# A change to a kernel

A Trainium2 kernel in Tile. Each change is traced through the code before it is run; then its result is given, and at the end why.

## The inputs

From the reference program:

~~~python
D_MODEL = 1024
BATCH = 1
SEQ = 512
DEPTH = 1
MIX_WIDTH = D_MODEL
CONV_WIDTH = MIX_WIDTH // 2
CONV_GROUPS = 8
CONV_K = 3
RET_WIDTH = MIX_WIDTH - CONV_WIDTH
RET_HEADS = 4
RET_HEAD_DIM = RET_WIDTH // RET_HEADS
RET_CHUNK = 128
ROPE_BASE = 10000.0
D_FF = 4 * D_MODEL
NORM_EPS = 1e-6
IN_COLS = 3 * CONV_WIDTH + 4 * RET_WIDTH
HEAD_DIM = 64
N_FOX_HEADS = 8
N_DSA_HEADS = 8
N_IDX_HEADS = 4
IDX_DIM = 64
TOPK_MAX = 256
Q_BLOCK = 128
N_BUCKETS = 32
MAX_DISTANCE = 128
D_FF_2 = 4 * D_MODEL
EPS = 1e-6
FOX_W = N_FOX_HEADS * HEAD_DIM
DSA_W = N_DSA_HEADS * HEAD_DIM
SPLIT_SIZES = [
    FOX_W, FOX_W, FOX_W,
    N_FOX_HEADS,
    DSA_W, DSA_W, DSA_W,
    N_IDX_HEADS * IDX_DIM,
    IDX_DIM,
    N_IDX_HEADS,
    D_MODEL, D_MODEL,
]
D_IN = int(sum(SPLIT_SIZES))
SPLIT_POINTS = [int(v) for v in np.cumsum(SPLIT_SIZES)[:-1]]
_drawn_inputs = setup_inputs
def setup_inputs(seed=0):
    out = dict(first_inputs(seed))
    for name, value in second_inputs(seed + 1).items():
        if name != "x":
            out[name + "_2"] = value
    return out
def setup_inputs(seed=0):
    import zlib
    import numpy as np
    out = dict(_drawn_inputs(seed))
    spreads = {}
    factors = {'ret_norm_g': 2.887,
     'g_norm1_2': 5.156,
     'b_forget_2': 7.234,
     'g_norm2_2': 3.928,
     'g_final_2': 2.906}
    for name, (base, spread) in spreads.items():
        noise = np.random.default_rng([zlib.crc32(name.encode()), seed]).standard_normal(out[name].shape)
        drawn = base * np.exp(spread * noise) if base else spread * noise
        out[name] = __import__('jax').numpy.asarray(drawn.astype(out[name].dtype))
    for name, factor in factors.items():
        out[name] = (out[name] * factor).astype(out[name].dtype)
    return out
~~~

## The kernel

This version passes the check below. Parts that the changes do not touch are left out, as marked.

~~~python
import numpy as np
import concourse.bass as bass
from concourse import mybir
F32 = mybir.dt.float32
F32R = mybir.dt.float32r
AF = mybir.ActivationFunctionType
OP = mybir.AluOpType
AX = mybir.AxisListType
S = 512
D = 1024
NT = S // 128
KT = D // 128
EPS = 1e-6
NEG = -1.0e30
LOWEST = -3.0e38
N_OUT = (1, S, D)
LAG = 3
WARM = 10
RATE = (0.55, 0.8)
VECS = [("norm1_g", 8), ("conv_w", 12), ("conv_norm_g", 4), ("norm2_g", 8), ("final_norm_g", 8),
        ("g_norm1_2", 8), ("g_norm2_2", 8), ("b_ada_2", 48)]
VOFF, _o = {}, 0
# ... lines 23 to 25 left out
NV = _o
def weight_groups():
    g = []
    def full(key, w, c0, n, r0=0):
        for j in range(n):
            g.append(((key, j), w, r0, 8, c0 + 256 * j, 256))
# ... lines 32 to 36 left out
        for key, c0 in (("cc", 512), ("ch", 1024), ("cb", 0)):
# ... lines 38 to 58 left out
    for up, down in (((0, 1), 0), ((2,), 1), ((3,), 2), ((), 3)):
        for c in up:
            full("m%d" % c, "w_mlp1_2", 1024 * c, 4)
        for hf in range(2):
            for kk in range(2):
                g.append((("o%d" % down, 2 * hf + kk), "w_mlp2_2", 1024 * down + 512 * kk, 4, 512 * hf, 512))
    return g
GROUPS = weight_groups()
GIDX = {k[0]: j for j, k in enumerate(GROUPS)}
def laid_out(inp):
# ... lines 69 to 75 left out
    out.update(k)
    w = np.empty((len(GROUPS), 128, 2048), np.float32)
    for j, (_, name, r0, nk, c0, nc_) in enumerate(GROUPS):
        w[j] = f[name][r0:r0 + 128 * nk, c0:c0 + nc_].reshape(nk, 128, nc_).transpose(1, 0, 2).reshape(128, 2048)
    out["wts"] = w
# ... lines 81 to 114 left out
def dap(ap, off, dims):
    return bass.AP(tensor=ap.tensor, offset=ap.offset + off, ap=dims)
class Kern:
    def __init__(self, nc, tc, I, out, dbg=None):
        self.nc, self.tc, self.I, self.out, self.dbg = nc, tc, I, out, dbg
        self.gdma, self.gsplit = {}, {}
        self.y, self.qkv, self.gates = {}, {}, {}
        self.pend = self.wait = None
        self.banks = []
    def S8(self, shape, dt=F32, name="s8t"):
        return self.s8.tile(shape, dt, tag="s8", name=name)
    def act(self, nk, dt, name):
        aps = []
        for t0 in range(0, nk, 4):
            t = self.S8([128, min(4, nk - t0), S], dt, name)
            aps += [t[:, j, :] for j in range(min(4, nk - t0))]
        return aps
    def W5(self, name, dt=F32, n=S):
        return self.wk.tile([128, n], dt, tag="w5", name=name)
    def X4(self, name, n=D):
        return self.wk.tile([128, n], F32, tag="x4", bufs=3, name=name)
    def P(self, tag, name):
        return self.ps.tile([128, S], F32, tag=tag, bufs={"M": 3, "A": 2, "B": 2, "C": 1}[tag], name=name)
    def small(self, n, name):
        return self.sm.tile([128, n], F32, tag="sm", name=name)
    def dump(self, name, aps):
        if self.dbg is None or name not in self.dbg:
            return
        for j, ap in enumerate(aps):
            self.nc.gpsimd.dma_start(self.dbg[name][j], ap if ap.dtype == F32 else ap.bitcast(F32))
    def col(self, name, j=0, n=1):
        o = VOFF[name] + j
        return self.V[:, o:o + n]
    def wdma(self, j):
        if j >= len(GROUPS) or j in self.gdma:
            return
        nk, ncol = GROUPS[j][3], GROUPS[j][5]
        if GROUPS[j][0] == ("qi", 0):
            raw = self.S8([128, nk, ncol], F32, "raw")
        else:
            raw = self.wp.tile([128, nk, ncol], F32, tag="raw", bufs=2, name="raw")
        self.nc.sync.dma_start(raw, self.I["wts"][j].rearrange("p (k c) -> p k c", k=nk))
        self.gdma[j] = raw
    def wsplit(self, j, part, parts=2, by_k=False):
        if j >= len(GROUPS):
            return
        nc = self.nc
        self.wdma(j)
        raw = self.gdma[j]
        nk, ncol = GROUPS[j][3], GROUPS[j][5]
        if j not in self.gsplit:
            if GROUPS[j][0] in (("rq", 0), ("qi", 0), ("m0", 0), ("m0", 1)):
                hi, lo = (self.S8([128, nk, ncol], F32R, "wqi") for _ in range(2))
            else:
                hi = self.wp.tile([128, nk, ncol], F32R, tag="whi", bufs=2, name="whi")
                lo = self.wp.tile([128, nk, ncol], F32R, tag="wlo", bufs=2, name="wlo")
            self.gsplit[j] = (hi, lo, set())
        hi, lo, done = self.gsplit[j]
        if (part, parts) in done:
            return
        done.add((part, parts))
        if by_k:
            ks = slice(part * nk // parts, (part + 1) * nk // parts)
            a, b, c = raw[:, ks, :], hi[:, ks, :], lo[:, ks, :]
        else:
            cs = slice(part * ncol // parts, (part + 1) * ncol // parts)
            a, b, c = raw[:, :, cs], hi[:, :, cs], lo[:, :, cs]
        if GROUPS[j][0][0] == "o3":
            g = self.gB[:, 0, GROUPS[j][4] + cs.start:GROUPS[j][4] + cs.stop]
            nc.vector.tensor_tensor(a, a, g.unsqueeze(1).to_broadcast([128, nk, cs.stop - cs.start]), op=OP.mult)
        nc.scalar.activation(b, a, AF.Copy)
        nc.vector.tensor_tensor(c, a, b.bitcast(F32), op=OP.subtract)
    def group(self, key):
        j = GIDX[key]
        for p in range(2):
            if j not in self.gsplit or len(self.gsplit[j][2]) < 2:
                self.wsplit(j, p)
        self.wdma(j + 1)
        return self.gsplit[j][0], self.gsplit[j][1]
    def mm3(self, ps, lh, ll, rh, rl, start, stop):
        mm = self.nc.tensor.matmul
        mm(ps, lh, rh, start=start, stop=False)
        mm(ps, lh, rl, start=False, stop=False)
        mm(ps, ll, rh, start=False, stop=stop)
    def tiles_T(self, cols, xh, xl, ts=slice(0, S), ks=None, part=(True, True), pss=None):
        nk = cols[0][0].shape[1]
        ks = list(range(nk)) if ks is None else ks
        n = ts.stop - ts.start
        if pss is None:
            pss = [self.P(self.banks.pop(0) if self.banks else "M" if j < 3 else "C", "mmps")[:, :n]
                   for j in range(len(cols))]
        for k in ks:
            for ps, (hi, lo, m) in zip(pss, cols):
                cs = slice(m * 128, (m + 1) * 128)
                self.mm3(ps, hi[:, k, cs], lo[:, k, cs], xh[k][:, ts], xl[k][:, ts],
                         part[0] and k == ks[0], part[1] and k == ks[-1])
        return pss
    def tile_N(self, ps, hi, lo, i, xh, xl, k0=0, nk=8, start=True, stop=True):
        mm = self.nc.tensor.matmul
        ts = slice(i * 128, (i + 1) * 128)
        for k in range(nk):
            mm(ps, xh[k0 + k][:, ts], hi[:, k, :], start=start and k == 0, stop=False)
            mm(ps, xl[k0 + k][:, ts], hi[:, k, :], start=False, stop=False)
            mm(ps, xh[k0 + k][:, ts], lo[:, k, :], start=False, stop=stop and k == nk - 1)
    def units_T(self, key, xh, xl, evac, m0=0):
        j = GIDX[key]
        nm = GROUPS[j][5] // 128
        def make(m):
            def mm():
                hi, lo = self.group(key)
                ps, = self.tiles_T([(hi, lo, m)], xh, xl)
                return lambda: evac(m0 + m, ps)
            return mm, [(j + 1, p) for p in range(2) if m == p * (nm // 2)], nm == 4
        return [make(m) for m in range(nm)]
    def units_N(self, key, xh, xl, evac):
        j = GIDX[key]
        def make(b):
            def mm():
                hi, lo = self.group(key)
                ps = self.P("M", "mmps")
                for t in range(2):
                    self.tile_N(ps[:, 256 * t:256 * t + 256], hi, lo, 2 * b + t, xh, xl)
                return lambda: evac(b, ps)
            return mm, [(j + 1, b)], False
        return [make(b) for b in range(2)]
    def later(self, f=None):
        if self.wait:
            self.wait()
        self.wait = f
    def flush(self):
        if self.pend:
            self.pend()
            self.pend = None
    def unit(self, u, front=None, fill=None, chain=None):
        if front:
            front()
        ev = u[0]()
        if chain:
            chain.chain_a()
        for j, p in u[1]:
            if p or chain:
                self.wsplit(j, p)
        if chain:
            chain.chain_b()
        self.flush()
        for j, p in u[1]:
            self.wsplit(j, p)
        if fill:
            fill()
        self.pend = ev
    def rstd(self, dst, ss, n, width, bias=EPS):
        ms = self.small(width, "ms")
        if isinstance(bias, float):
            self.nc.vector.tensor_scalar(ms, ss, 1.0 / n, bias, op0=OP.mult, op1=OP.add)
        else:
            self.nc.vector.scalar_tensor_tensor(ms, ss, 1.0 / n, bias, op0=OP.mult, op1=OP.add)
        self.nc.gpsimd.tensor_tensor(dst, ms, self.mhalf[:, :width], op=OP.pow)
    def colsum(self, ps1, sq, i):
        self.nc.tensor.matmul(ps1, sq[:, i * 128:(i + 1) * 128], self.ones[:, 0:1], start=True, stop=True)
    def hilo(self, hi, lo, src, scale=None):
        nc = self.nc
        if scale is None:
            nc.scalar.activation(hi, src, AF.Copy)
            nc.vector.tensor_tensor(lo, src, hi.bitcast(F32), op=OP.subtract)
        else:
            nc.scalar.mul(hi, src, scale)
            nc.vector.scalar_tensor_tensor(lo, src, scale, hi.bitcast(F32), op0=OP.mult, op1=OP.subtract)
    def bcast_cols(self, cols, tag, name):
        ps = self.P(tag, name)
        for i in range(cols.shape[1]):
            self.nc.tensor.transpose(ps[:, i * 128:(i + 1) * 128], cols[:, i:i + 1].to_broadcast([128, 128]),
                                     self.ident)
        return ps[:, :128 * cols.shape[1]]
    def norm_apply(self, items):
        nc = self.nc
        last = None
        for hi, lo, src, g, rB, shift in items:
            t = self.W5("na")[:, :src.shape[1]]
            nc.vector.scalar_tensor_tensor(t, src, g, rB, op0=OP.mult, op1=OP.mult)
            nc.scalar.activation(hi, t, AF.Identity, bias=shift)
            if last:
                last()
            last = lambda t=t, hi=hi, lo=lo, shift=shift: nc.vector.scalar_tensor_tensor(
                lo, t, shift, hi.bitcast(F32), op0=OP.add, op1=OP.subtract)
        last()
    def start(self):
        nc, I, cp = self.nc, self.I, self.cp
        self.ones = cp.tile([128, 128], F32, name="ones")
        nc.vector.memset(self.ones, 1.0)
        self.mhalf = cp.tile([128, 16], F32, name="mhalf")
        nc.vector.memset(self.mhalf, -0.5)
        warm = self.small(1, "warm")
        nc.scalar.activation(warm, self.ones[:, 0:1], AF.Tanh)
        if WARM:
            ps = self.P("A", "wu")
            for _ in range(WARM):
                nc.tensor.matmul(ps[:, :128], self.ones, self.ones, start=True, stop=True)
        C = cp.tile([128, NV + 258], F32, name="C")
        nc.gpsimd.dma_start(C, I["consts"])
        self.V, self.ident = C[:, :NV], C[:, NV:NV + 128]
        self.mask, self.ind = C[:, NV + 128:NV + 256], C[:, NV + 256:NV + 258]
        self.ht = [self.S8([128, 4, S], F32, "hT") for _ in range(2)]
        self.h = [self.ht[k // 4][:, k % 4, :] for k in range(KT)]
        raw, parts = [], []
        for g in range(2):
            raw.append(self.wp.tile([128, 8, 256], F32, tag="raw", bufs=2, name="raw"))
            parts.append(I["wts"][g].rearrange("p (k c) -> p k c", k=8))
            self.gdma[g] = raw[g]
        chunks = ((0, 1), (1, 2), (2, 4), (4, 6), (6, 8))
        for a, b in chunks:
            nc.sync.dma_start(raw[0][:, a:b, :], parts[0][:, a:b, :])
            nc.sync.dma_start(self.ht[a // 4][:, a % 4:a % 4 + b - a, :], I["x_t"][:, a:b, :])
            nc.sync.dma_start(raw[1][:, a:b, :], parts[1][:, a:b, :])
        self.rope = self.S8([128, 2, S], F32, "rope")
        nc.sync.dma_start(self.rope, I["k_rope"].rearrange("p (a s) -> p a s", a=2))
        ssq = self.W5("ssq1")
        uh, ul = self.act(KT, F32R, "uh"), self.act(KT, F32R, "ul")
        self.uh, self.ul = uh, ul
        pss = [self.P("MMMC"[j], "mmps") for j in range(4)]
        def square(k):
            if k == 0:
                nc.scalar.activation(ssq, self.h[k], AF.Square)
            else:
                sq = self.W5("sq1")
                nc.scalar.activation(sq, self.h[k], AF.Square)
                self.later(lambda: nc.vector.tensor_tensor(ssq, sq, ssq, op=OP.add))
        for a, b in chunks:
            for k in range(a, b):
                self.hilo(uh[k], ul[k], self.h[k], self.col("norm1_g", k))
                for g in range(2):
                    if k == a:
                        self.wsplit(g, a // (b - a), KT // (b - a), by_k=True)
                    hi, lo = self.gsplit[g][:2]
                    self.tiles_T([(hi, lo, 0), (hi, lo, 1)], uh, ul, ks=[k], part=(k == 0, k == 7),
                                 pss=pss[2 * g:2 * g + 2])
                    if (k, g) == (KT - 1, 0):
                        for q in range(KT - 1 - LAG, KT):
                            square(q)
                        self.later()
                        for p in range(2):
                            self.wsplit(2, p)
# ... lines 356 to 360 left out
    def stats1(self, ssq):
        nc, cp = self.nc, self.cp
        self.rs, self.rsh = cp.tile([128, 4], F32, name="rs1"), cp.tile([128, 4], F32, name="rsh1")
        ps = self.P("A", "st1")
        for i in range(NT):
            self.colsum(ps[:, i:i + 1], ssq, i)
        self.rstd(self.rs, ps[:, 0:4], D, 4)
        nc.vector.tensor_scalar(self.rsh, self.rs, 0.5, None, op0=OP.mult)
    def spread_rstd1(self):
        nc = self.nc
        pb = self.bcast_cols(self.rs, "A", "rB")
        self.rB, self.rBB = self.W5("rB"), self.W5("rBB")
        for a in range(2):
            nc.vector.tensor_tensor(self.rope[:, a, :], pb, self.rope[:, a, :], op=OP.mult)
        nc.scalar.copy(self.rB, pb)
        nc.vector.tensor_tensor(self.rBB, self.rB, self.rB, op=OP.mult)
# ... lines 377 to 386 left out
        def late_loads():
            nc.gpsimd.dma_start(self.dec, self.I["k_dec"].rearrange("p (h s) -> p h s", h=4))
            rg["b"] = self.W5("rgb")
            nc.gpsimd.dma_start(rg["b"], dap(self.I["ret_norm_g"], 0, [[0, 128], [1, S]]))
        def ev_rope(dst):
            def ev(m, ps):
                t1, t2 = self.W5("rp1"), self.W5("rp2")
                nc.scalar.copy(t2[0:64], ps[64:128])
                nc.scalar.copy(t2[64:128], ps[0:64])
                nc.vector.tensor_tensor(t1, ps, cosT, op=OP.mult)
                nc.vector.tensor_tensor(t2, t2, sinT, op=OP.mult)
                nc.vector.tensor_tensor(dst[m], t1, t2, op=OP.add)
            return ev
        def ev_v(g):
            def ev(b, ps):
                for t in range(2):
                    i = 2 * b + t
                    nc.scalar.mul(self.rv[:, i, g * 256:(g + 1) * 256], ps[:, 256 * t:256 * t + 256],
                                  self.rs[:, i:i + 1])
            return ev
        def ev_g(g):
            def ev(b, ps):
                cs = slice(g * 256, (g + 1) * 256)
                for t in range(2):
                    i = 2 * b + t
                    p = ps[:, 256 * t:256 * t + 256]
                    w = self.W5("th", n=256)
                    nc.scalar.activation(w, p, AF.Tanh, scale=self.rsh[:, i:i + 1])
                    nc.vector.scalar_tensor_tensor(w, w, 1.0, p, op0=OP.add, op1=OP.mult)
                    nc.vector.scalar_tensor_tensor(self.G[:, i, cs], w, self.rsh[:, i:i + 1], rg["b"][:, cs],
                                                   op0=OP.mult, op1=OP.mult)
            return ev
        def ev_cc(j, ps):
            t = self.W5("cp", n=S + 2)
            nc.vector.memset(t[:, 0:2], 0.0)
            nc.vector.tensor_tensor(t[:, 2:], ps, self.rBB, op=OP.mult)
            prod[j] = t
        def ev_ch(j, ps):
            t = prod.pop(j)
            nc.vector.tensor_tensor(t[:, 2:], ps, t[:, 2:], op=OP.mult)
            c = self.W5("cv")
            nc.vector.tensor_scalar(c, t[:, 0:S], self.col("conv_w", j), None, op0=OP.mult)
            nc.vector.scalar_tensor_tensor(c, t[:, 1:S + 1], self.col("conv_w", 4 + j), c, op0=OP.mult, op1=OP.add)
            nc.vector.scalar_tensor_tensor(c, t[:, 2:S + 2], self.col("conv_w", 8 + j), c, op0=OP.mult, op1=OP.add)
            nc.vector.tensor_tensor(c, c, self.rB, op=OP.mult)
            cv[j] = c
        csq = {}
        def ev_cb(j, ps):
            y = cv[j]
            nc.vector.tensor_tensor(y, ps, y, op=OP.mult)
            csq[j] = self.W5("csq")
            nc.scalar.activation(csq[j], y, AF.Square)
# ... lines 439 to 499 left out
        for key, ev in (("rv", ev_v), ("rg", ev_g)):
# ... lines 501 to 506 left out
        def plan(g, *slots):
            for n in slots:
                side.setdefault(n, []).append(lambda: next(g))
# ... lines 510 to 532 left out
    def ada_start(self):
        self.cB = self.X4("cB")
        self.nc.gpsimd.dma_start(self.cB, dap(self.I["c_2"], 0, [[0, 128], [1, D]]))
        self.adac = self.cp.tile([128, 48], F32, name="adacc")
        self.adaj = 0
        self.adaw = {}
    def ada_load(self, j):
        if j < 48:
            self.adaw[j] = self.X4("adaw")
            self.nc.gpsimd.dma_start(self.adaw[j], self.I["w_ada_t"][j])
# ... lines 543 to 555 left out
    def ada_end(self):
        nc = self.nc
        self.ada = self.cp.tile([128, 48], F32, name="ada")
        nc.vector.tensor_tensor(self.ada, self.adac, self.col("b_ada_2", 0, 48), op=OP.add)
        self.cg1 = self.cp.tile([128, 8], F32, name="cg1")
# ... lines 561 to 563 left out
        self.cg2 = self.cp.tile([128, 8], F32, name="cg2")
        nc.vector.scalar_tensor_tensor(self.cg2, self.ada[:, 32:40], 1.0, self.col("g_norm2_2", 0, 8),
                                       op0=OP.add, op1=OP.mult)
        self.gh = self.cp.tile([128, 8], F32, name="gh")
# ... lines 568 to 573 left out
        def ev(m, ps):
            h = self.h[m]
            nc.vector.tensor_tensor(h, ps, h, op=OP.add)
            self.hilo(self.u2h[m], self.u2l[m], h, self.col("norm2_g", m))
            if m == 0:
                nc.scalar.activation(self.ssq, h, AF.Square)
            else:
                sq = self.W5("sq")
                nc.scalar.activation(sq, h, AF.Square)
                nc.vector.tensor_tensor(self.ssq, sq, self.ssq, op=OP.add)
# ... lines 584 to 611 left out
    def l1_rstd2(self):
        nc = self.nc
        self.r2B = self.W5("r2B")
        ps = self.P("A", "r2ps")
        nc.tensor.matmul(ps, self.ones, self.ssq, start=True, stop=True)
        t = self.W5("r2t")
        nc.vector.tensor_scalar(t, ps, 1.0 / D, EPS, op0=OP.mult, op1=OP.add)
        nc.vector.reciprocal(self.r2B, t)
    def up_evac(self, hh, hl, by=None):
        nc = self.nc
        def ev(m, ps, ts=slice(0, S)):
            r = self.W5("relu")[:, :ts.stop - ts.start]
            if by is None:
                nc.scalar.activation(r, ps, AF.Relu)
                nc.vector.tensor_tensor(r, r, r, op=OP.mult)
            else:
                nc.vector.scalar_tensor_tensor(r, ps, 0.0, by, op0=OP.max, op1=OP.mult)
                nc.vector.scalar_tensor_tensor(r, ps, 0.0, r, op0=OP.max, op1=OP.mult)
            nc.scalar.activation(hh[m][:, ts], r, AF.Copy)
            nc.vector.tensor_tensor(hl[m][:, ts], r, hh[m].bitcast(F32)[:, ts], op=OP.subtract)
        return ev
    def mlp_up(self, key, c, uh, ul, store, skip=0, by=None):
        if c not in store:
            store[c] = (self.act(8, F32R, "hdh"), self.act(8, F32R, "hdl"))
        ev = self.up_evac(*store[c], by=by)
        return [u for g in range(skip, 4) for u in self.units_T((key % c, g), uh, ul, ev, 2 * g)]
    def l1_down(self, c, store, acc):
        nc = self.nc
        hh, hl = store[c]
        def ev(m, ps, ts=slice(0, S)):
            h = self.h[m]
            if c == 0:
                nc.scalar.copy(acc[m], ps)
            elif c == 1:
                nc.vector.tensor_tensor(acc[m], ps, acc[m], op=OP.add)
            elif c == 2:
                nc.vector.tensor_tensor(acc[m], ps, acc[m], op=OP.add)
                nc.vector.tensor_tensor(acc[m], acc[m], self.r2B, op=OP.mult)
                nc.vector.tensor_tensor(h, acc[m], h, op=OP.add)
            else:
                nc.vector.tensor_tensor(h, ps, h, op=OP.add)
                self.squares(m, h)
# ... lines 654 to 657 left out
    def squares(self, m, h):
        nc = self.nc
        t = self.X4("sqn").rearrange("p (w c) -> p w c", w=2) if m else None
        d = t if m else self.sqs
        nc.scalar.activation(d[:, 0], h, AF.Square)
        nc.scalar.activation(d[:, 1], h, AF.Square, scale=self.col("final_norm_g", m))
        if m:
            self.later(lambda: nc.vector.tensor_tensor(self.sqs, t, self.sqs, op=OP.add))
# ... lines 666 to 698 left out
    def boundary(self):
# ... lines 700 to 703 left out
        TS = [slice(0, 256), slice(256, 512)]
        fg = self.col("final_norm_g", 0, 8)
        pss, r1, rf, pb = {}, {}, {}, {}
        def mm(m, th):
            hi, lo = self.gsplit[GIDX["dn3", m // 2]][:2]
            if th == 0:
                pss[m] = self.P("M" if m < 7 else "C", "mmps")
            self.tiles_T([(hi, lo, m % 2)], hh, hl, TS[th], pss=[pss[m][:, TS[th]]])
        def ev(m, th):
            ts = TS[th]
            sq = self.W5("sqh").rearrange("p (w c) -> p w c", w=2)
            h = self.h[m][:, ts]
            nc.vector.tensor_tensor(h, pss[m][:, ts], h, op=OP.add)
            nc.scalar.activation(sq[:, 0], h, AF.Square)
            nc.scalar.activation(sq[:, 1], h, AF.Square, scale=fg[:, m:m + 1])
            self.later(lambda: nc.vector.tensor_tensor(self.sqs[:, :, ts], sq, self.sqs[:, :, ts], op=OP.add))
        def stats(th):
            ps = self.P("A", "bst")
            for w in range(2):
                for i in range(2):
                    self.colsum(ps[:, 2 * w + i:2 * w + i + 1], self.sqs[:, w], 2 * th + i)
            em = self.small(2, "em")
            rf[th] = self.cp.tile([128, 2], F32, name="rf%d" % th)
            r1[th] = self.small(2, "r1")
            nc.vector.tensor_scalar(em, ps[:, 0:2], EPS / D, EPS * EPS, op0=OP.mult, op1=OP.add)
            self.rstd(r1[th], ps[:, 2:4], D, 2, bias=em)
            self.rstd(rf[th], ps[:, 0:2], D, 2)
        def spread(th):
            pb[th] = self.bcast_cols(r1[th], "B", "r1B")
        def apply(th, ks):
            ts = TS[th]
            self.norm_apply([(uh[k][:, ts], ul[k][:, ts], self.h[k][:, ts], self.cg1[:, k:k + 1], pb[th],
                              self.ada[:, k:k + 1]) for k in ks])
        def split(key):
            for p in range(2):
                self.wsplit(GIDX[key], p)
# ... lines 740 to 768 left out
        self.qi, self.kk = qi[:, 0:2], qi[:, 2]
        self.sf = self.W5("sf")
        def first_evac(th, pss):
            nc.scalar.copy(self.sf[:, TS[th]], pss[0])
            for m in range(2):
                nc.scalar.copy(self.qi[:, m, TS[th]], pss[1 + m])
# ... lines 775 to 784 left out
        def rest():
            first_evac(1, p1)
            nc.vector.tensor_copy(self.kk[0:64], self.sf[0:64])
            nc.vector.tensor_copy(self.kk[64:128], self.sf[0:64])
# ... lines 789 to 805 left out
    def l2_small_load(self):
        nc = self.nc
        t = self.S8([128, 2, 8, 128], F32R, "shi")
        self.shi, self.slo = t[:, 0], t[:, 1]
        r = self.X4("sraw").rearrange("p (k c) -> p k c", k=8)
        nc.gpsimd.dma_start(r, self.I["wsmall"])
        nc.scalar.activation(self.shi, r, AF.Copy)
        nc.vector.tensor_tensor(self.slo, r, self.shi.bitcast(F32), op=OP.subtract)
    def l2_forget(self):
# ... lines 815 to 817 left out
        R = slice(96, 104)
# ... lines 819 to 835 left out
        self.wi = self.l2.tile([128, NT, 4], F32, tag="wi", name="wi")
# ... lines 837 to 841 left out
        self.Ft = self.l2.tile([128, NT, 8], F32, tag="Ft", name="Ft")
        nc.vector.tensor_copy(self.Ft, pF.rearrange("p (i c) -> p i c", i=NT)[:, :, 96:104])
        yield
    def bias_load(self):
        nc, I = self.nc, self.I
        self.rb = self.l2.tile([32, 8], F32, tag="rb", name="rb")
        nc.gpsimd.dma_start(self.rb, I["rel_bias_2"])
        self.oh = self.X4("oh", n=640)
        nc.gpsimd.dma_start(self.oh[0:32], I["k_onehot"])
        self.bf = self.l2.tile([128, 1], F32, tag="bf", name="bf")
        nc.gpsimd.dma_start(self.bf[96:104], dap(I["b_forget_2"], 0, [[1, 8], [1, 1]]))
    def bias_table(self):
        nc = self.nc
        t = self.X4("rbt", n=640)
        for c0, n in ((0, 512), (512, 128)):
            p = self.P("A", "rbp")
            nc.tensor.matmul(p[0:8, :n], self.rb, self.oh[0:32, c0:c0 + n], start=True, stop=True)
            nc.vector.tensor_copy(t[0:8, c0:c0 + n], p[0:8, :n])
        nc.gpsimd.dma_start(self.bd, t[0:8])
    def l2_select(self):
        nc = self.nc
        self.sel = self.S8([128, 3, S], F32, "sel")
        for i in (3, 2, 1):
            W = 128 * (i + 1)
            isc = self.W5("isc")
            for hd in range(4):
                R = slice(64 * (hd % 2), 64 * (hd % 2) + 64)
# ... lines 869 to 882 left out
            for r in range(16):
                m8 = self.sm.tile([128, 8], F32, tag="m8", bufs=2, name="m8")
# ... lines 885 to 898 left out
        def evq(m, ps):
            nc.scalar.mul(q[m], ps, 0.125)
        def evk(m, ps):
            nc.scalar.copy(k[m], ps)
        def evv(g):
            return lambda b, ps: nc.scalar.copy(v[:, 2 * b:2 * b + 2, g * 256:(g + 1) * 256],
                                                ps.rearrange("p (t c) -> p t c", t=2))
# ... lines 906 to 912 left out
    def gate_units(self, kind):
        g = self.gates[kind] = self.act(KT, F32, "g" + kind)
        ev = lambda m, ps: self.nc.scalar.activation(g[m], ps, AF.Tanh, scale=0.5)
        return [u for j in range(4) for u in self.units_T(("g" + kind, j), self.uh, self.ul, ev, 2 * j)]
    def yacts(self, kind):
        self.y[kind] = (self.act(4, F32R, "y%sh" % kind), self.act(4, F32R, "y%sl" % kind))
# ... lines 919 to 924 left out
        def ev_bf(m, ps):
            g = self.gates["f"][m]
            nc.vector.scalar_tensor_tensor(g, g, 1.0, ps, op0=OP.add, op1=OP.mult)
# ... lines 928 to 931 left out
        at = Attention(self)
# ... lines 933 to 942 left out
            def front(n=n, tick=tick):
                if n in (1, 4):
                    step(fg, 1)
                if tick:
                    at.front()
# ... lines 948 to 970 left out
        def ev(m, ps):
            t = self.W5("br")
            nc.vector.scalar_tensor_tensor(t, self.gates["d"][m], 1.0, ps, op0=OP.add, op1=OP.mult)
            nc.vector.tensor_tensor(t, t, self.gates["f"][m], op=OP.add)
            self.hilo(self.mh[m], self.ml[m], t)
# ... lines 976 to 982 left out
    def l2_wout(self):
        nc = self.nc
        self.sqc = self.W5("sqc")
        TS = [slice(0, 256), slice(256, 512)]
        pss, r, pb = {}, {}, {}
        def ev(m, ps):
            x = self.x2[m]
            nc.vector.scalar_tensor_tensor(x, ps, self.gh[:, m:m + 1], x, op0=OP.mult, op1=OP.add)
            if m == 0:
                nc.scalar.activation(self.sqc, x, AF.Square)
            else:
                s = self.W5("sq2")
                nc.scalar.activation(s, x, AF.Square)
                self.later(lambda: nc.vector.tensor_tensor(self.sqc, s, self.sqc, op=OP.add))
        def evh(m, th):
            ts = TS[th]
            x = self.x2[m][:, ts]
            q = self.W5("sqh")[:, :256]
            nc.vector.scalar_tensor_tensor(x, pss[m][:, ts], self.gh[:, m:m + 1], x, op0=OP.mult, op1=OP.add)
            nc.scalar.activation(q, x, AF.Square)
            self.later(lambda: nc.vector.tensor_tensor(self.sqc[:, ts], q, self.sqc[:, ts], op=OP.add))
        def mm(m, th):
            hi, lo = self.gsplit[GIDX["wo2", m // 2]][:2]
            if th == 0:
                pss[m] = self.P("M" if m < 7 else "C", "mmps")
            self.tiles_T([(hi, lo, m % 2)], self.mh, self.ml, TS[th], pss=[pss[m][:, TS[th]]])
        def stats(th):
            ps = self.P("A", "nst")
            for i in range(2):
                self.colsum(ps[:, i:i + 1], self.sqc, 2 * th + i)
            r[th] = self.small(2, "r22")
            self.rstd(r[th], ps[:, 0:2], D, 2)
        def spread(th):
            pb[th] = self.bcast_cols(r[th], "B", "r2Bp")
        def apply(th, ks):
            ts = TS[th]
            self.norm_apply([(uh[k][:, ts], ul[k][:, ts], self.x2[k][:, ts], self.cg2[:, k:k + 1], pb[th],
                              self.ada[:, 24 + k:25 + k]) for k in ks])
        def split(key):
            for p in range(2):
                self.wsplit(GIDX[key], p)
        g = self.group(("wo2", 0))
        cols = [(g[0], g[1], 0), (g[0], g[1], 1)]
        p0 = self.tiles_T(cols, self.mh, self.ml, ks=[0, 1, 2, 3], part=(True, False))
        self.flush()
        split(("wo2", 1))
        self.tiles_T(cols, self.mh, self.ml, ks=[4, 5, 6, 7], part=(False, True), pss=p0)
        self.pend = lambda: [ev(m, p0[m]) for m in range(2)]
        for u in self.units_T(("wo2", 1), self.mh, self.ml, ev, 2):
# ... lines 1032 to 1035 left out
        for m in (4, 5):
            mm(m, 0)
        self.flush()
        split(("wo2", 3))
        split(("m0", 0))
        self.wdma(GIDX["m0", 1])
        evh(4, 0)
        evh(5, 0)
        for m in (6, 7):
            mm(m, 0)
            evh(m, 0)
        self.later()
        split(("m0", 1))
        mm(4, 1)
        stats(0)
        evh(4, 1)
        mm(5, 1)
        spread(0)
        evh(5, 1)
        apply(0, range(0, 4))
        mm(6, 1)
        evh(6, 1)
        self.wdma(GIDX["m0", 2])
        apply(0, range(4, 5))
        mm(7, 1)
        evh(7, 1)
        self.later()
        apply(0, range(5, 7))
        store = {0: (self.act(8, F32R, "hdh"), self.act(8, F32R, "hdl"))}
        upv = self.up_evac(*store[0])
        q0 = self.gsplit[GIDX["m0", 0]]
        c0 = [(q0[0], q0[1], m) for m in range(2)]
        pa = self.tiles_T(c0, uh, ul, TS[0], ks=[0, 1, 2, 3], part=(True, False))
        stats(1)
        apply(0, range(7, 8))
        q1 = self.gsplit[GIDX["m0", 1]]
        c1 = [(q1[0], q1[1], m) for m in range(2)]
        self.tiles_T(c0, uh, ul, TS[0], ks=[4, 5, 6, 7], part=(False, True), pss=pa)
        spread(1)
        apply(1, range(KT))
# ... lines 1076 to 1089 left out
    def x2_natural(self):
        nc = self.nc
        self.x2n = [self.S8([128, 2, D], F32, "x2n") for _ in range(2)]
        for i in range(NT):
            for hf in range(2):
                ps = self.P("AB"[hf], "x2T")
                for j in range(4):
                    nc.tensor.transpose(ps[:, j * 128:(j + 1) * 128], self.x2[4 * hf + j][:, i * 128:(i + 1) * 128],
                                        self.ident)
                nc.scalar.copy(self.x2n[i // 2][:, i % 2, hf * 512:(hf + 1) * 512], ps)
            yield
        self.gB = self.S8([128, 2, D], F32, "gB")
        nc.gpsimd.dma_start(self.gB[:, 1, :], dap(self.I["g_final_2"], 0, [[0, 128], [1, D]]))
        for hf in range(2):
            nc.scalar.copy(self.gB[:, 0, hf * 512:(hf + 1) * 512],
                           self.bcast_cols(self.ada[:, 40 + 4 * hf:44 + 4 * hf], "AB"[hf], "g2p"))
        yield
    def l2_down(self, c, store):
        nc = self.nc
        hh, hl = store[c]
        last = c == 3
        if last:
            self.ssf, self.base = self.l2.tile([128, 12], F32, name="ssf"), self.l2.tile([128, 4], F32, name="base")
        units = []
        for hf in range(2):
            cs = slice(hf * 512, (hf + 1) * 512)
            pss = {}
            def make(kk, i, hf=hf, cs=cs, pss=pss):
                key = ("o%d" % c, 2 * hf + kk)
                halves = last and hf == 1 and i == NT - 1
                def residual(ps, cs, acc):
                    n = cs.stop - cs.start
                    t = self.W5("dt")[:, :n]
                    x = self.x2n[i // 2][:, i % 2, cs]
                    if last:
                        nc.vector.tensor_tensor(x, ps, x, op=OP.add)
                    else:
                        nc.vector.tensor_tensor(t, ps, self.gB[:, 0, cs], op=OP.mult)
                        nc.vector.tensor_tensor(x, t, x, op=OP.add)
                    if last:
                        nc.scalar.activation(t, x, AF.Square, accum_out=self.ssf[:, acc:acc + 1])
                def ev():
                    if kk == 0 or halves:
                        return
                    residual(pss[i], cs, 3 * i + hf)
                    if last and hf:
                        self.later()
                    if last:
                        self.scaled(i, hf)
                def mm():
                    hi, lo = self.group(key)
                    if kk == 0:
                        pss[i] = [self.P(t, "dn")[:, :256] for t in "MC"] if halves else self.P("AB"[i // 2], "dn")
                    if not halves:
                        self.tile_N(pss[i], hi, lo, i, hh, hl, 4 * kk, 4, start=(kk == 0), stop=(kk == 1))
                        return ev
                    for b in range(2):
                        bs = slice(256 * b, 256 * b + 256)
                        self.tile_N(pss[i][b], hi[:, :, bs], lo[:, :, bs], i, hh, hl, 4 * kk, 4, start=(kk == 0),
                                    stop=(kk == 1))
                        if kk == 1:
                            if b == 0:
                                self.flush()
                            if b:
                                self.later()
                            residual(pss[i][b], slice(cs.start + 256 * b, cs.start + 256 * b + 256), 3 * i + 1 + b)
                            self.scaled(i, 1 + b)
                    return ev
                return mm, [(GIDX[key] + 1, i // 2)] if i % 2 == 0 else [], True
            units += [make(kk, i) for kk in range(2) for i in range(NT)]
        return units
    def scaled(self, i, part):
        nc = self.nc
        x = self.x2n[i // 2][:, i % 2, :]
        g = self.gB[:, 1, :]
        ss = self.ssf[:, 3 * i:3 * i + 3]
        base = self.base[:, i:i + 1]
        final = i == NT - 1
        if part == 0:
            nc.vector.tensor_scalar(base, ss[:, 0:1], 1.0 / D, EPS, op0=OP.mult, op1=OP.add)
            nc.vector.tensor_tensor(x[:, :512], x[:, :512], g[:, :512], op=OP.mult)
            return
        if final and part == 1:
            nc.vector.scalar_tensor_tensor(base, ss[:, 1:2], 1.0 / D, base, op0=OP.mult, op1=OP.add)
            nc.vector.tensor_tensor(x[:, 512:768], x[:, 512:768], g[:, 512:768], op=OP.mult)
            return
        ms, r = self.small(1, "ms"), self.small(1, "fr")
        nc.vector.scalar_tensor_tensor(ms, ss[:, part:part + 1], 1.0 / D, base, op0=OP.mult, op1=OP.add)
        nc.gpsimd.tensor_tensor(r, ms, self.mhalf[:, 0:1], op=OP.pow)
        of = self.out.rearrange("b s d -> (b s) d")[i * 128:(i + 1) * 128, :]
        if final:
            nc.vector.tensor_tensor(x[:, 768:], x[:, 768:], g[:, 768:], op=OP.mult)
            nc.vector.tensor_scalar(x[:, 512:], x[:, 512:], r, None, op0=OP.mult)
            nc.sync.dma_start(of[:, 512:], x[:, 512:])
            nc.scalar.mul(x[:, :512], x[:, :512], r)
            nc.scalar.dma_start(of[:, :512], x[:, :512])
            return
        (nc.vector if i == NT - 2 else nc.gpsimd).tensor_tensor(x[:, 512:], x[:, 512:], g[:, 512:], op=OP.mult)
        def end():
            nc.vector.tensor_scalar(x[:, 512:], x[:, 512:], r, None, op0=OP.mult)
            nc.scalar.mul(x[:, :512], x[:, :512], r)
            nc.sync.dma_start(of, x)
        self.later(end)
    def l2_mlp(self, store):
        up = lambda c, **k: self.mlp_up("m%d", c, self.uh, self.ul, store, **k)
        dn = lambda c: self.l2_down(c, store)
        xn = self.x2_natural()
        for n, f in enumerate((lambda: up(0, skip=2), lambda: up(1), lambda: dn(0), lambda: up(2), lambda: dn(1),
                               lambda: up(3), lambda: dn(2), lambda: dn(3))):
            for j, u in enumerate(f()):
                if n == 0 and j < 4:
                    next(xn)
                if n == 1 and j == 0:
                    next(xn)
                self.unit(u)
        self.flush()
    def build(self, upto=99):
        tc = self.tc
        from contextlib import ExitStack
        with ExitStack() as st:
            P = lambda name, bufs, **kw: st.enter_context(tc.tile_pool(name=name, bufs=bufs, **kw))
            self.cp = P("const", 1)
            self.s8 = P("s8", 16)
            self.wp = P("wts", 1)
            self.wk = P("work", 8)
            self.sm = P("small", 8)
            self.l2 = P("l2", 1)
            dr = P("dram", 1, space=bass.MemoryType.DRAM)
            self.x1d = [dr.tile([128, S], F32, name="x1d%d" % k) for k in range(KT)]
            self.fd = dr.tile([8, S], F32, name="fd")
            self.bd = dr.tile([8, 640], F32, name="bd")
# ... lines 1221 to 1237 left out
class Attention:
    def __init__(self, K):
        self.K, self.nc = K, K.nc
        self.ticks = [(kind, a, ii) for kind in "fd" for a in range(4) for ii in ((3,), (2,), (1, 0))]
        self.n = 0
        self.lg, self.bh, self.PT, self.qk = {}, {}, {}, {}
        self.pv_at, self.yev = {}, None
    def done(self):
        return self.n > len(self.ticks) + 1
    def bias(self, t):
        if t >= len(self.ticks) or t % 3:
            return
        kind, a, _ = self.ticks[t]
        for h in (2 * a, 2 * a + 1):
            bh = self.bh[kind, h] = self.K.W5("bh")
            if kind == "f":
                self.nc.sync.dma_start(bh, dap(self.K.fd, h * S, [[0, 128], [1, S]]))
            else:
                self.nc.sync.dma_start(bh, dap(self.K.bd, h * 640, [[1, 128], [1, S]]))
    def parts(self, t):
        _, a, ii = self.ticks[t]
        r = []
        for par in range(2):
            o = 0
            for i in ii:
                r.append((2 * a + par, i, S * par + o, o, 128 * (i + 1)))
                o += 128 * (i + 1)
        return r
    def prep(self, t):
        if t >= len(self.ticks):
            return
        nc, K = self.nc, self.K
        kind = self.ticks[t][0]
        lg = self.lg[t] = K.X4("lg")
        for h, i, o, _, W in self.parts(t):
            d, bh = lg[:, o:o + W], self.bh[kind, h]
            if kind == "f":
                nc.scalar.activation(d, bh[:, :W], AF.Identity, bias=K.Ft[:, i, h:h + 1])
                nc.gpsimd.tensor_tensor(d[:, W - 128:], d[:, W - 128:], K.mask, op=OP.add)
            else:
                m = K.mask if i == 0 else K.sel[:, i - 1, :W]
                nc.vector.tensor_tensor(d, bh[:, W - 1::-1], m, op=OP.add)
    def front(self):
# ... lines 1281 to 1283 left out
        if n < len(self.ticks):
# ... lines 1285 to 1288 left out
            for i in ii:
                W = 128 * (i + 1)
                for par in range(2):
                    R = slice(64 * par, 64 * par + 64)
                    nc.tensor.matmul(self.qk[n][par][:, o:o + W], q[a][R, i * 128:(i + 1) * 128], k[a][R, :W],
                                     start=True, stop=True)
                o += W
        if n - 2 in self.pv_at:
            kind, a = self.pv_at.pop(n - 2)
            v = K.qkv[kind][2]
            po = K.P("C", "po")
            for j in range(NT):
                for par in range(2):
                    h = 2 * a + par
                    nc.tensor.matmul(po[64 * par:64 * par + 64, j * 128:], v[:, j, h * 64:(h + 1) * 64],
                                     self.PT[kind, h][:, j, j * 128:], start=(j == 0), stop=(j == NT - 1),
                                     skip_group_check=True)
            yh, yl = K.y[kind]
            self.yev = lambda a=a: K.hilo(yh[a], yl[a], po)
        self.tev = []
        if 0 <= n - 1 < len(self.ticks):
            kind, a, ii = self.ticks[n - 1]
            lg = self.lg.pop(n - 1)
# ... lines 1312 to 1324 left out
    def chain_a(self):
        nc, K, n = self.nc, self.K, self.n
        self.now = []
        if n < len(self.ticks):
            lg, qk = self.lg[n], self.qk.pop(n)
            for h, i, o, b, W in self.parts(n):
                st = K.sm.tile([128, 4], F32, tag="st", bufs=8, name="st")
# ... lines 1332 to 1350 left out
_INS = ["x", "norm1_g", "w_in", "conv_w", "conv_norm_g", "ret_norm_g", "w_out", "norm2_g", "w_up", "w_down",
        "final_norm_g", "c_2", "w_ada_2", "b_ada_2", "g_norm1_2", "w_in_2", "b_forget_2", "rel_bias_2",
        "w_branch_fox_2", "w_branch_dsa_2", "w_out_2", "g_norm2_2", "w_mlp1_2", "w_mlp2_2", "g_final_2"]
def kernel(**inputs):
# ... lines 1355 to 1359 left out
    I = {n: nc.dram_tensor(n, a.shape, mybir.dt.from_np(a.dtype), kind="ExternalInput").ap()
         for n, a in arrays.items()}
    out = nc.dram_tensor("out_0", N_OUT, F32, kind="ExternalOutput").ap()
# ... lines 1363 to 1367 left out
~~~

## The check

Each version is built for the chip and then run in the instruction-level simulator with its race detector on. The run must end, and the outputs must be finite and agree with the reference within bounds. A version can fail by a data race, a semaphore race, a deadlock, NaN or inf, wrong values, a read of memory that it has not written, or a refusal by the build. The simulator fills memory that was never written with NaN and refuses most reads of bytes that still belong to an earlier tile. Tile gives a tile its slot at its first write; tiles of one tag take their slots in the order in which the code first writes them, while other ready work may be reordered; a deadlock over slots is found when the kernel is built.

## Change 1, to the kernel above

~~~diff
--- before.py
+++ after.py
@@ -177,11 +177,12 @@
             ks = slice(part * nk // parts, (part + 1) * nk // parts)
             a, b, c = raw[:, ks, :], hi[:, ks, :], lo[:, ks, :]
         else:
-            cs = slice(part * ncol // parts, (part + 1) * ncol // parts)
+            cs = slice(part * ncol // parts, (part + 1) * ncol // parts) if part >= 0 else slice(0, ncol)
             a, b, c = raw[:, :, cs], hi[:, :, cs], lo[:, :, cs]
-        if GROUPS[j][0][0] == "o3":
+        if part < 0:
             g = self.gB[:, 0, GROUPS[j][4] + cs.start:GROUPS[j][4] + cs.stop]
             nc.vector.tensor_tensor(a, a, g.unsqueeze(1).to_broadcast([128, nk, cs.stop - cs.start]), op=OP.mult)
+            return
         nc.scalar.activation(b, a, AF.Copy)
         nc.vector.tensor_tensor(c, a, b.bitcast(F32), op=OP.subtract)
     def group(self, key):
@@ -238,9 +239,9 @@
             return mm, [(j + 1, b)], False
         return [make(b) for b in range(2)]
     def later(self, f=None):
-        if self.wait:
-            self.wait()
-        self.wait = f
+        w, self.wait = self.wait, f
+        if w:
+            w()
     def flush(self):
         if self.pend:
             self.pend()
@@ -1132,9 +1133,8 @@
                     if kk == 0 or halves:
                         return
                     residual(pss[i], cs, 3 * i + hf)
-                    if last and hf:
+                    if last:
                         self.later()
-                    if last:
                         self.scaled(i, hf)
                 def mm():
                     hi, lo = self.group(key)
@@ -1148,48 +1148,53 @@
                         self.tile_N(pss[i][b], hi[:, :, bs], lo[:, :, bs], i, hh, hl, 4 * kk, 4, start=(kk == 0),
                                     stop=(kk == 1))
                         if kk == 1:
+                            self.later()
                             if b == 0:
                                 self.flush()
-                            if b:
-                                self.later()
                             residual(pss[i][b], slice(cs.start + 256 * b, cs.start + 256 * b + 256), 3 * i + 1 + b)
-                            self.scaled(i, 1 + b)
+                            self.later()
+                    if kk == 1:
+                        self.scaled(i, 1)
                     return ev
-                return mm, [(GIDX[key] + 1, i // 2)] if i % 2 == 0 else [], True
+                nxt = GIDX[key] + 1
+                if nxt < len(GROUPS) and GROUPS[nxt][0][0] == "o3":
+                    return mm, [(nxt, i - 1)] if i < 3 else [], True
+                return mm, [(nxt, i // 2)] if i % 2 == 0 else [], True
             units += [make(kk, i) for kk in range(2) for i in range(NT)]
         return units
-    def scaled(self, i, part):
+    def scaled(self, i, hf):
         nc = self.nc
         x = self.x2n[i // 2][:, i % 2, :]
         g = self.gB[:, 1, :]
         ss = self.ssf[:, 3 * i:3 * i + 3]
         base = self.base[:, i:i + 1]
         final = i == NT - 1
-        if part == 0:
+        cs = slice(512 * hf, 512 * hf + 512)
+        (nc.gpsimd if hf and i < NT - 2 else nc.vector).tensor_tensor(x[:, cs], x[:, cs], g[:, cs], op=OP.mult)
+        if hf == 0:
             nc.vector.tensor_scalar(base, ss[:, 0:1], 1.0 / D, EPS, op0=OP.mult, op1=OP.add)
-            nc.vector.tensor_tensor(x[:, :512], x[:, :512], g[:, :512], op=OP.mult)
-            return
-        if final and part == 1:
-            nc.vector.scalar_tensor_tensor(base, ss[:, 1:2], 1.0 / D, base, op0=OP.mult, op1=OP.add)
-            nc.vector.tensor_tensor(x[:, 512:768], x[:, 512:768], g[:, 512:768], op=OP.mult)
             return
         ms, r = self.small(1, "ms"), self.small(1, "fr")
-        nc.vector.scalar_tensor_tensor(ms, ss[:, part:part + 1], 1.0 / D, base, op0=OP.mult, op1=OP.add)
-        nc.gpsimd.tensor_tensor(r, ms, self.mhalf[:, 0:1], op=OP.pow)
         of = self.out.rearrange("b s d -> (b s) d")[i * 128:(i + 1) * 128, :]
-        if final:
-            nc.vector.tensor_tensor(x[:, 768:], x[:, 768:], g[:, 768:], op=OP.mult)
-            nc.vector.tensor_scalar(x[:, 512:], x[:, 512:], r, None, op0=OP.mult)
-            nc.sync.dma_start(of[:, 512:], x[:, 512:])
-            nc.scalar.mul(x[:, :512], x[:, :512], r)
-            nc.scalar.dma_start(of[:, :512], x[:, :512])
-            return
-        (nc.vector if i == NT - 2 else nc.gpsimd).tensor_tensor(x[:, 512:], x[:, 512:], g[:, 512:], op=OP.mult)
+        def rstd():
+            if final:
+                nc.vector.scalar_tensor_tensor(base, ss[:, 1:2], 1.0 / D, base, op0=OP.mult, op1=OP.add)
+            k = 2 if final else 1
+            nc.vector.scalar_tensor_tensor(ms, ss[:, k:k + 1], 1.0 / D, base, op0=OP.mult, op1=OP.add)
+            nc.gpsimd.tensor_tensor(r, ms, self.mhalf[:, 0:1], op=OP.pow)
+            self.wait = end
         def end():
             nc.vector.tensor_scalar(x[:, 512:], x[:, 512:], r, None, op0=OP.mult)
             nc.scalar.mul(x[:, :512], x[:, :512], r)
-            nc.sync.dma_start(of, x)
-        self.later(end)
+            if final:
+                nc.sync.dma_start(of[:, 512:], x[:, 512:])
+                nc.scalar.dma_start(of[:, :512], x[:, :512])
+            else:
+                nc.sync.dma_start(of, x)
+        self.wait = rstd
+        if final:
+            self.later()
+            self.later()
     def l2_mlp(self, store):
         up = lambda c, **k: self.mlp_up("m%d", c, self.uh, self.ul, store, **k)
         dn = lambda c: self.l2_down(c, store)
~~~

### Trace

1. The diff, hunk by hunk:
- `wsplit`: `part < 0` selects all `ncol` columns, multiplies `raw` by `gB` in place and returns. The "o3" test goes. Touches `raw`, `gB`, the `done` set.
- `later`: stores `f` into `self.wait` before calling the old closure, where it used to store after.
- `ev` in `l2_down`: `later()` now runs for both halves of the last chunk, followed by `scaled(i, hf)`.
- The `halves` loop: `later()` before `flush()` and after `residual`, and one `scaled(i, 1)` after the loop.
- Unit extras: when the next group is "o3", the parts are `i - 1` for `i < 3`.
- `scaled`: takes `hf`, multiplies one 512-column half by `g`, and defers two closures, `rstd` and `end`, through `self.wait`. Touches `ms`, `r`, `base`, `ssf`, `x2n` and `out`.

2. Are all parts of each "o3" group issued in a usable order? `weight_groups` places ("o3", 0) just after ("o2", 3), so the units of ("o2", 3) meet `GROUPS[nxt][0][0] == "o3"`. They carry (nxt, -1), (nxt, 0) and (nxt, 1) at i = 0, 1, 2. In `unit`, -1 is truthy, so it is issued before `flush`; 0 follows `flush` in the next unit; 1 comes in the unit after. The multiply thus precedes both splits in the code. The second `wsplit` loop finds `(part, parts) in done` and returns, so nothing is scaled twice.

3. `group` tests `len(self.gsplit[j][2]) < 2`, and (-1, 2) now counts as an entry. Could part 1 be skipped because the count is already 2? `group(("o3", n))` first runs at that group's own i = 0 unit, after all three entries exist. The set has 3 members and both real parts are done, so the count does no harm. After ("o3", 3), `nxt` equals `len(GROUPS)`; the test `nxt < len(GROUPS)` guards the index, and `wsplit` returns on `j >= len(GROUPS)`.

4. Shapes of the scaling: `cs = slice(0, 512)` and `GROUPS[j][4]` is 0 or 512, so `g` is 512 columns inside the 1024 of `gB[:, 0]`. It is broadcast to [128, 4, 512], the shape of `raw`. All operands are SBUF F32 on VectorE. `gB` is written by the fifth `next(xn)` at n = 1, j = 0 in `l2_mlp`, well before any o3 group. The access is covered.

5. Does the altered `later` disturb its older users? Elsewhere the closures passed as `f` are adds that do not set `self.wait`. For those, storing before calling gives the same result as storing after. Only a closure that sets `self.wait` itself, namely `rstd`, behaves differently; that is what the reordering serves.

6. Now `self.wait` on the last chunk. For hf = 0, `ev` calls `later()` with `self.wait` empty, or drains what an earlier stage left, and `scaled(i, 0)` returns after `base`. It sets nothing, so hf = 1 begins with `self.wait` None.

7. For hf = 1, kk = 0, each `ev` returns on `if kk == 0 or halves`. For kk = 1 each `unit` flushes the preceding unit's `ev`:
- Unit i = 1 flushes ev of row tile 0: `residual`, `later()` with None, then `scaled(0, 1)`, which ends in `self.wait = rstd` (rstd0).
- Unit i = 2 flushes ev of row tile 1: `residual`, then `later()`, which takes rstd0, sets the wait to None and calls it. rstd0 issues `ms`, the `pow` into `r`, and sets `self.wait = end` (end0). The next line is `self.scaled(i, hf)` for tile 1, ending in `self.wait = rstd` (rstd1).

8. Is end0 run anywhere before that assignment overwrites it? Between `later()` and `self.wait = rstd` there are only the `tensor_tensor`, the tile calls and the `rearrange`. None calls `later`. `unit(u)` in `l2_mlp` has no `fill`, `front` or `chain`, and `residual` and `wsplit` do not call `later`. The only reference to end0 was `self.wait`, and it is replaced, so the closure is lost.

9. The remaining tiles:
- Unit i = 3, b = 0: the new `later()` runs rstd1 and leaves end1. `flush()` runs ev of tile 2, whose `later()` runs end1; `scaled(2, 1)` then leaves rstd2. After `residual`, `later()` runs rstd2 and leaves end2.
- b = 1: `later()` runs end2, and the second `later()` finds None.
- `scaled(3, 1)` sets rstd3; its first `later()` runs rstd3 and its second runs end3.

Tiles 1, 2 and 3 are therefore stored; only tile 0 is missed.

10. What does the loss leave? end0 holds the two multiplications by `r` and `nc.sync.dma_start(of, x)` for `i * 128` = 0. The other stores go to rows 128 to 511 only. The removed code reached the store by `self.later(end)`, and the next row's `later()` issued it. No other printed line writes `out` rows 0 to 127; the elided lines of `build` and `kernel` are not guessed at. Those 128 x 1024 elements of the DRAM output stay unwritten, and such memory holds NaN in the simulator.

11. Would something else fail before the end? `ms` and `r` come from tag "sm" with 8 slots and are first written in the order ms0, r0, ms1, r1 and so on, as the closures run; `r` of tile 0 is merely never read. The final tile's sums use `ssf` columns 9, 10 and 11, each written by a `residual` before rstd3. The `x` halves are squared before `scaled` multiplies them, and Tile tracks that write after read. GpSimd touches only SBUF there. No deadlock, race or illegal operand shows up.

12. Forecast: the split rework and the shapes hold. The certain fault is the overwritten `self.wait`, which drops the store of the first row tile on every schedule. The build and the run should complete, and the output check should then meet NaN in rows 0 to 127. Wrong finite values would arise only if the output buffer started out as something other than NaN.

Verdict before the run: it produces NaN or inf (chance of passing: 3 in 100).

### Result

The version produced NaN or inf.

~~~text
output 0 (1, 512, 1024): relative error nan (under 2e-2 is asked for); farthest at (0, 0, 0): nan for -1.6719441413879395; 131072 of 524288 elements are not finite
~~~

## Trying a fix

Steps 7 and 8 found it: the 131072 non-finite elements are 128 x 1024, tile 0's rows, beginning at (0, 0, 0). `self.wait = rstd` must instead issue the pending `end`; `self.later(rstd)` does so, while `self.wait = end` in `rstd` overwrites only None.

~~~diff
--- before.py
+++ after.py
@@ -1192,5 +1192,5 @@
             else:
                 nc.sync.dma_start(of, x)
-        self.wait = rstd
+        self.later(rstd)
         if final:
             self.later()
~~~

For tile 1, `later(rstd)` stores rstd1 and then issues end0, so rows 0 to 127 are stored. Tiles 0, 2 and 3 reach the line with an empty `self.wait`, and the final two `later()` calls still run rstd3 and end3. Slot order in tag "sm" is unchanged, since end0 writes no new tile. The NaN may have hidden wrong values elsewhere, for instance in the scaled o3 weights, but the traced order of that scaling holds, so this risk is small. Chance of passing: 95 in 100.

The patched version passed the check.

The pass confirms that the lost `end` was the only failing fault and that the NaN hid nothing in the other rows or in the scaled "o3" weights that the check's bounds would catch; the patched version was not run on a chip. The patch cures the fault: it adds no instruction beyond tile 0's missing `end`, keeps the two deferred steps, and gives up no part of the change.

## Why change 1 failed

The rule comes from the code: one slot holds one pending closure, so whatever it holds has to be issued, or taken out to be issued, before the next assignment replaces it. In the passing original, `scaled` deferred a single closure by `self.later(end)`, which first issued any closure still pending, and the next tile's `later` call ran it.

On a chip (not run) the failing program has no store for those rows, so they would hold whatever was there before. The harm follows from the code, since the instructions are never issued.

The trace in hindsight. The forecast was right. Steps 7 and 8 decided it: one `later()` between `scaled(0, 1)` and `scaled(1, 1)` against two chained closures. Steps 9 and 10 hold too: tiles 1, 2 and 3 are drained fully, and the loss is one row tile.

Step 5's "Elsewhere" covers users of `later` partly in left-out lines, and step 10 left the hidden parts of `build` and `kernel` open. The result settles the second doubt: nothing else wrote those rows. It also settles that the output buffer started as NaN. The failing message alone did not show that the finite values were right; the patched version's pass bears out steps 2 to 5 and 11 as far as the check reaches.

To carry over. When a change splits one deferred closure into a chain held in a single slot, count the drains between the start of one item's chain and the start of the next, for the first, middle and last item. A store that takes out and issues what the slot held, as `self.later(rstd)` does, counts as a drain. Where any item has fewer drains than closures, a closure is lost.
